# A change to a kernel

A Trainium2 kernel in raw Bass. Each change is traced through the code before it is run; then its result is given, and at the end why.

## The inputs

From the reference program:

~~~python
D_MODEL = 1024
BATCH = 1
SEQ = 256
DEPTH = 2
DEC_BATCH = 8
DEC_SEQ = 8
PAST_LEN = 2048
PAGE_SIZE = 128
GDN_HEADS = 4
GDN_DK = 128
GDN_DV = 128
CONV_W = 4
HG_HEADS = 4
HG_DK = 128
HG_DV = 128
RET_HEADS = 4
RET_DK = 128
RET_DV = 256
ROPE_BASE = 10000.0
D_FF = 4 * D_MODEL
CHUNK = 64
EPS = 1e-6
GDN_QK = GDN_HEADS * GDN_DK
GDN_V = GDN_HEADS * GDN_DV
GDN_CONV_DIM = 2 * GDN_QK + GDN_V
HG_K = HG_HEADS * HG_DK
HG_V = HG_HEADS * HG_DV
RET_K = RET_HEADS * RET_DK
RET_V = RET_HEADS * RET_DV
SPLITS = (GDN_CONV_DIM, GDN_V, GDN_HEADS, GDN_HEADS, HG_K, HG_K, HG_V, HG_V, RET_K, RET_K, RET_V, RET_V, D_MODEL, D_MODEL, D_MODEL)
N_IN = GDN_CONV_DIM + GDN_V + 2 * GDN_HEADS + 2 * HG_K + 2 * HG_V + 2 * RET_K + 2 * RET_V + 3 * D_MODEL
kernel_name = "hybrid_gdn_hgrn2_retention_decoder_step"
_drawn_inputs = setup_inputs
def setup_inputs(seed: int = 0) -> dict:
    key = jax.random.key(seed)
    ks = jax.random.split(key, 24)
    def nrm(k, shape, scale):
        return scale * jax.random.normal(k, shape, jnp.float32)
    dt = jnp.exp(jax.random.uniform(ks[9], (DEPTH, GDN_HEADS), jnp.float32, math.log(1e-3), math.log(1e-1)))
    return {
        "x_prompt": nrm(ks[0], (BATCH, SEQ, D_MODEL), 1.0),
        "x_sample": nrm(ks[1], (DEC_BATCH, DEC_SEQ, D_MODEL), 1.0),
        "state_gdn": nrm(ks[2], (DEPTH, DEC_BATCH, GDN_HEADS, GDN_DK, GDN_DV), 0.3),
        "state_gdn_conv": nrm(ks[3], (DEPTH, DEC_BATCH, CONV_W - 1, GDN_CONV_DIM), 1.0),
        "state_hgrn": nrm(ks[4], (DEPTH, DEC_BATCH, HG_HEADS, HG_DK, HG_DV), 0.3),
        "state_ret": nrm(ks[5], (DEPTH, DEC_BATCH, RET_HEADS, RET_DK, RET_DV), 1.0),
        "norm_mix": 1.0 + nrm(ks[6], (DEPTH, D_MODEL), 0.02),
        "norm_ffn": 1.0 + nrm(ks[7], (DEPTH, D_MODEL), 0.02),
        "norm_final": 1.0 + nrm(ks[8], (D_MODEL,), 0.02),
        "w_in": nrm(ks[10], (DEPTH, D_MODEL, N_IN), D_MODEL ** -0.5),
        "gdn_conv": nrm(ks[11], (DEPTH, CONV_W, GDN_CONV_DIM), 0.5),
        "gdn_a_log": jnp.log(jax.random.uniform(ks[12], (DEPTH, GDN_HEADS), jnp.float32, 1.0, 16.0)),
        "gdn_dt_bias": dt + jnp.log(-jnp.expm1(-dt)),
        "gdn_norm": 1.0 + nrm(ks[13], (DEPTH, GDN_DV), 0.02),
        "hgrn_lb": nrm(ks[14], (DEPTH, HG_K), 0.5),
        "hgrn_norm": 1.0 + nrm(ks[15], (DEPTH, HG_DV), 0.02),
        "w_br_gdn": nrm(ks[16], (DEPTH, GDN_V, D_MODEL), GDN_V ** -0.5),
        "w_br_hgrn": nrm(ks[17], (DEPTH, HG_V, D_MODEL), HG_V ** -0.5),
        "w_br_ret": nrm(ks[18], (DEPTH, RET_V, D_MODEL), RET_V ** -0.5),
        "w_out": nrm(ks[19], (DEPTH, D_MODEL, D_MODEL), D_MODEL ** -0.5),
        "w_up": nrm(ks[20], (DEPTH, D_MODEL, D_FF), D_MODEL ** -0.5),
        "w_down": nrm(ks[21], (DEPTH, D_FF, D_MODEL), D_FF ** -0.5),
    }
def setup_inputs(seed=0):
    import zlib
    import numpy as np
    out = dict(_drawn_inputs(seed))
    spreads = {}
    factors = {'norm_final': 27.067, 'gdn_norm': 52.542, 'hgrn_norm': 61.431, 'norm_ffn': 4.675}
    for name, (base, spread) in spreads.items():
        noise = np.random.default_rng([zlib.crc32(name.encode()), seed]).standard_normal(out[name].shape)
        drawn = base * np.exp(spread * noise) if base else spread * noise
        out[name] = __import__('jax').numpy.asarray(drawn.astype(out[name].dtype))
    for name, factor in factors.items():
        out[name] = (out[name] * factor).astype(out[name].dtype)
    return out
~~~

## The kernel

This version passes the check below. Parts that the changes do not touch are left out, as marked.

~~~python
import math
from contextlib import ExitStack
import numpy as np
import concourse.bass as bass
from concourse import mybir
from concourse.alu_op_type import AluOpType as ALU
ACT = mybir.ActivationFunctionType
F32 = mybir.dt.float32
U8 = mybir.dt.uint8
P = 128
DEPTH = 2
D = 1024
KT = D // P
SEQ, SB, ST = 256, 8, 8
T = SEQ + SB * ST
HEADS = 4
DV_RET = 256
# ... lines 18 to 20 left out
CHUNKS = ((0, P), (P, P), (SEQ, SB * ST))
SAMPLE = 2
HIST = 3
RAW_P = HIST + SEQ
RAW_S = HIST + ST
RAW = RAW_P + SB * RAW_S
CONV = RAW - HIST
LEVELS = (1, 2, 4, 8, 16, 32, 64)
# ... lines 29 to 40 stand in the diff
BA_COLUMN = 2048
PAR = {}
# ... lines 43 to 55 left out
def shape_constants():
# ... lines 57 to 68 left out
    half = P // 2
# ... lines 70 to 92 left out
    for lv, h in enumerate(LEVELS):
        pair = (i[:, None] // (2 * h)) == (i[None, :] // (2 * h))
        up = pair & (i[:, None] % (2 * h) < h) & (i[None, :] % (2 * h) >= h)
# ... lines 96 to 99 left out
UNITS = []
UNIT_AT = {}
# ... lines 102 to 108 left out
for _kind, _slots, _tiles in (
# ... lines 110 to 112 left out
        ("g_c", ["g_c0", "g_c1"], 4), ("gate_b", ["gate_b0", "gate_b1"], 4), ("br_b", ["br_b"], 8),
        ("gate_c", ["gate_c0", "gate_c1"], 4), ("br_c", ["br_c0", "br_c1"], 4), ("out", ["out0", "out1"], 4),
# ... lines 115 to 124 stand in the diff
TEMP_ORDER = {u: n for n, u in enumerate(TEMP_UNITS)}
SILU_NO = {u: n for n, u in enumerate(u for u in TEMP_UNITS if UNITS[u][0] in SILU_KINDS)}
ROT_NO = {u: n for n, u in enumerate(u for u in TEMP_UNITS if UNITS[u][0] not in SILU_KINDS)}
EXP_BOUND = 1e18
TABLE_SET = "natural_log_exp_and_others"
# ... lines 130 to 136 stand in the diff
    for item, w in zip(core, slack):
        out.append(item)
        sum_ += w
        upto = int(sum_ * len(units) / sum(slack) + 0.5)
        out += units[done:upto]
        done = upto
    return out + units[done:]
def levels_of(c):
    return 3 if c == SAMPLE else 7
GDN_CORE = []
for _c in range(3):
    GDN_CORE += [("g_bc", _c), ("g_gram", _c)]
    for _lv in range(1, levels_of(_c)):
# ... lines 150 to 156 stand in the diff
    for _lv in range(levels_of(_c)):
        if _lv + 1 < levels_of(_c):
# ... lines 159 to 171 stand in the diff
        out += [item] + ([("square", norm, m - 1)] if m else [])
    return out + [("square", norm, len(units) - 1), ("rms", norm)]
GDN_TAIL = [("g_s", _h) for _h in range(HEADS)]
SCHEDULE = ([("scale", 0)] + _raw[0:4] + [("conv", 0)] + _raw[4:8] + [("silu", 0), ("conv", 1)] + _raw[8:12]
            + merge([("silu", 1), ("conv", 2)] + [("l2", m) for m in range(8)] + [("silu", 2)], unit_list("f_b", "z_a"))
            + unit_list("ba") + [("ba",)]
# ... lines 178 to 186 stand in the diff
def nth(*item):
    return STAGE_NO[item] + 1
def trunk(nc, x_in, wpack, wba, par_in, nfin_in, lbd_in, const_in, mask_in, st_conv, st_gdn, st_hg, st_ret,
          y_out, o_conv, o_gdn_p, o_hg_p, o_ret_p, o_gdn_s, o_hg_s, o_ret_s):
# ... lines 191 to 206 stand in the diff
        act = arena[:, RAWN:RAWN + 12 * T].rearrange("p (m t) -> p m t", m=12)
        _o = RAWN + 12 * T
        zA = arena[:, _o:_o + 4 * T].rearrange("p (m t) -> p m t", m=4)
        _o += 4 * T
        newc = arena[:, _o:_o + 324].rearrange("p (m b t) -> p m b t", m=12, b=9)
# ... lines 212 to 229 stand in the diff
        temp = sb("temp", [P, 2, T])
        hist = temp[:, :, :].rearrange("p a t -> p (a t)")[:, 0:288]
        cst = sb("cst", [P, NCONST])
        masks = sb("masks", [P, 15, P], U8)
        parAll = sb("parAll", [P, DEPTH, NPAR])
# ... lines 235 to 241 stand in the diff
        eg = sb("eg", [P, 4, P])
        DT = sb("DT", [P, 4, P])
# ... lines 244 to 257 left out
        _tail = [arena[:, 8192 + 1024 * i:8192 + 1024 * i + 1024] for i in range(2)]
        _own = [sst[:, i].rearrange("p b v -> p (b v)") for i in range(2)]
# ... lines 260 to 265 stand in the diff
        def K(i):
            return ps[:, BANKS + i, :]
# ... lines 268 to 288 left out
        def chunk(ap, c):
            t0, n = CHUNKS[c]
# ... lines 291 to 296 left out
            return ap.rearrange("p m (b t) -> p m b t", b=SB)
        def blocks(ap, half):
# ... lines 299 to 311 stand in the diff
        wba_loaded = sem("wba_loaded")
        conv_ready = sem("conv_ready")
# ... lines 314 to 349 left out
        g_gated = sem("g_gated")
# ... lines 351 to 380 left out
        h_gated = sem("h_gated")
# ... lines 382 to 395 left out
        r_gated = sem("r_gated")
# ... lines 397 to 409 left out
        merged_added = sem("merged_added")
        hid_ready = sem("hid_ready")
        conv_out = sem("conv_out")
        gdn_out = sem("gdn_out")
# ... lines 414 to 416 left out
        ret_moved = [sem(f"ret_moved{i}") for i in range(8)]
# ... lines 418 to 426 left out
        def unit_no(u):
            return u + 1
        def bank_no(u):
            return u // BANKS + 1
        with nc.Block() as block:
            @block.sync
            def _(sp):
# ... lines 434 to 439 left out
                for s in range(AHEAD):
                    sp.dma_start(ring[:, s, :], wpack[0, s]).then_inc(slots_ahead, 16)
                sp.wait_ge(slots_ahead, 16 * AHEAD)
            @block.tensor
            def _(pe):
                pe.wait_ge(x_squared, 1)
# ... lines 446 to 449 left out
            def _(pool):
# ... lines 451 to 456 stand in the diff
                dve.wait_ge(loaded, 96)
# ... lines 458 to 473 left out
                nc.vector.tensor_tensor(llb, m, lbt[:, 8:12], ALU.subtract).then_inc(dve_seq, 1)
# ... lines 475 to 482 left out
            def _(a):
# ... lines 484 to 490 stand in the diff
                nc.scalar.activation(lbt[:, 8:12], lbt[:, 16:20], ACT.Abs).then_inc(act_seq, 1)
                a.wait_ge(act_seq, s(act_seq))
                nc.scalar.activation(lbt[:, 8:12], lbt[:, 8:12], ACT.Exp, scale=-1.0).then_inc(act_seq, 1)
# ... lines 494 to 496 left out
                nc.scalar.activation(rs[:], K(0)[:, 0:T], ACT.Ln, bias=C("eps"), scale=1.0 / D).then_inc(act_seq, 1)
# ... lines 498 to 500 left out
        def clear_semaphores():
            with nc.Block() as block:
                @block.gpsimd
                def _(pool):
# ... lines 505 to 508 left out
        with nc.Fori(0, DEPTH) as layer:
            with nc.Block() as block:
                @block.sync
# ... lines 512 to 582 stand in the diff
                            last = mm(K4(bank, rows, n_out)[:, hd, :], lhs(hd), rhs(hd), start=True, stop=True)
                        return last
                    for item in SCHEDULE:
# ... lines 586 to 588 left out
                        elif kind == "square":
                            norm, m = args
                            pe.wait_ge(x_squared, nth(*item))
# ... lines 592 to 829 left out
                def _(a):
# ... lines 831 to 837 left out
                    def rsqrt_of(out, src, scale, bias=None):
                        fn(out, src, ACT.Ln, bias=C("eps"), scale=scale).then_inc(act_seq, 1)
                        a.wait_ge(act_seq, s(act_seq))
# ... lines 841 to 847 stand in the diff
                            if m == 0:
                                a.wait_ge(unit_done, unit_no(UNIT_AT["gate_c", 7] if norm else UNIT_AT["up", 31]))
                            fn(h[:, m, :], x[:, m, :], ACT.Square).then_inc(x_squared, 1)
                        elif kind == "rms":
                            a.wait_ge(sumsq_ready, nth(*item))
                            rsqrt_of(rs[:], K(0)[:, 0:T], 1.0 / D).then_inc(rms_ready, 1)
                        elif kind == "unit":
# ... lines 855 to 861 stand in the diff
                                fn(raw[:, i, HIST:RAW_P], bank[:, 0:SEQ], ACT.Copy).then_inc(act_seq, 1)
                                a.wait_ge(act_seq, s(act_seq))
                                fn(raw[:, i, RAW_P:].rearrange("p (b t) -> p b t", b=SB)[:, :, HIST:],
                                               bank[:, SEQ:T].rearrange("p (b t) -> p b t", b=SB), ACT.Copy).then_inc(bank_read[u % BANKS], 1)
                                a.wait_ge(bank_read[u % BANKS], bank_no(u))
# ... lines 867 to 882 stand in the diff
                                    before = TEMP_UNITS[j - 2]
                                    if before in SILU_NO:
                                        a.wait_ge(bank_read[before % BANKS], bank_no(before))
                                    else:
                                        a.wait_ge(temp_used, ROT_NO[before] + 1)
                                if k in SILU_KINDS:
                                    fn(temp[:, j % 2, :], bank[:, 0:T], ACT.Exp, scale=-1.0).then_inc(temp_ready, 1)
# ... lines 890 to 1072 left out
                def _(dve):
                    v = Steps()
                    tt, ts, stt = nc.vector.tensor_tensor, nc.vector.tensor_scalar, nc.vector.scalar_tensor_tensor
                    nc.vector.tensor_copy(par[:], parAll[:, bass.ds(layer, 1), :].rearrange("p a n -> p (a n)")).then_inc(par_ready, 1)
# ... lines 1077 to 1080 left out
                        return tt(S3[:, 4:8, :], S3[:, 4:8, :], hi, ALU.add)
                    def fourb(ap):
# ... lines 1083 to 1096 stand in the diff
                            bank = ps[:, u % BANKS, :]
                            if k == "ba":
                                dve.wait_ge(unit_done, unit_no(u))
                                nc.vector.tensor_copy(bab[:, 0:2, :], bank[:, 0:16].rearrange("p (c n) -> p c n", c=2)).then_inc(dve_seq, 1)
                                dve.wait_ge(dve_seq, v(dve_seq))
                                nc.vector.tensor_copy(bab[0:64, 2, :], bank[0:64, 16:24]).then_inc(bank_read[u % BANKS], 1)
                                dve.wait_ge(bank_read[u % BANKS], bank_no(u))
                            elif k in SILU_KINDS:
# ... lines 1105 to 1113 left out
                                dst = {"z_a": zA, "z_b": zB, "q_b": qB, "g_c": gC}[k][:, i, :]
# ... lines 1115 to 1117 left out
                            elif k in ("q_c", "k_c"):
# ... lines 1119 to 1123 left out
                                dst = (qC if k == "q_c" else kC)[:, i, :]
# ... lines 1125 to 1380 left out
                        elif kind == "r_o":
# ... lines 1382 to 1385 left out
                            for hd in range(HEADS):
                                Sh = S_ret[:, hd * DV_RET:(hd + 1) * DV_RET]
                                src = K((4, 0)[hd // 2])[:, (hd % 2) * DV_RET:(hd % 2 + 1) * DV_RET]
# ... lines 1389 to 1418 left out
                def _(pool):
                    pl = Steps()
# ... lines 1421 to 1429 left out
                            .then_inc(hg_moved[i], 16)
                    def store_ret(i):
# ... lines 1432 to 1453 stand in the diff
                                pool.wait_ge(bank_read[u % BANKS], bank_no(u))
                                tt(merged[:, i, :], merged[:, i, :], gate[:, i, :], ALU.add).then_inc(merged_added, 1)
# ... lines 1456 to 1463 stand in the diff
                            if g < 2:
                                sqr = (kB, zB)[g]
                                part = act[:, 4 * g:4 * g + 4, :]
                                tt(sqr[:], part, part, ALU.mult).then_inc(l2sq_ready, 1)
                            else:
                                for b in range(9):
                                    o = SEQ if b == 0 else RAW_P + RAW_S * (b - 1) + ST
                                    nc.gpsimd.tensor_copy(newc[:, :, b, :], raw[:, :, o:o + HIST]).then_inc(pool_seq, 1)
                                    pool.wait_ge(pool_seq, pl(pool_seq))
# ... lines 1473 to 1621 left out
        with nc.Block() as block:
            @block.vector
            def _(dve):
# ... lines 1625 to 1628 left out
            def _(sp):
# ... lines 1630 to 1636 left out
def _slots(w, k_tiles):
    return w.reshape(k_tiles, P, -1).transpose(1, 0, 2).reshape(P, -1)
def kernel(**inputs):
# ... lines 1640 to 1645 left out
    def features(z):
        z = z.reshape(z.shape[:-1] + (-1, P))
# ... lines 1648 to 1667 stand in the diff
        s, e = PAR[name]
# ... lines 1669 to 1676 left out
    lb = features(a["hgrn_lb"])
# ... lines 1678 to 1684 stand in the diff
        "st_gdn": _np.ascontiguousarray(a["state_gdn"].transpose(0, 3, 2, 1, 4).reshape(DEPTH, P, 4096)),
# ... lines 1686 to 1690 left out
    args = [nc.dram_tensor("d_" + k, z.shape, _mybir.dt.from_np(z.dtype), kind="ExternalInput").ap() for k, z in arrays.items()]
# ... lines 1692 to 1703 left out
    return tuple(_np.ascontiguousarray(z) for z in out)
~~~

## The check

Each version is built for the chip and then run in the instruction-level simulator with its race detector on. The run must end, and the outputs must be finite and agree with the reference within bounds. A version can fail by a data race, a semaphore race, a deadlock, NaN or inf, wrong values, a read of memory that it has not written, or a refusal by the build. The simulator fills memory that was never written with NaN and refuses most reads of bytes that still belong to an earlier tile.

## Change 1, to the kernel above

~~~diff
--- before.py
+++ after.py
@@ -29,12 +29,15 @@
 DIAG = 7
 NEG_BIG = -1e30
 SLOT = 4096
-RING = 3
-AHEAD = 2
+PIECE = SLOT // 4
+RING = 6
+AHEAD = 4
+SPLIT_RING = 3
 SLOT_NAMES = (["q_a", "k_a", "v_a", "f_b", "z_a", "q_b", "i_b", "z_b", "gate_a0", "gate_a1", "br_a", "q_c", "k_c",
                "v_c0", "v_c1", "g_c0", "g_c1", "gate_b0", "gate_b1", "br_b", "gate_c0", "gate_c1", "br_c0", "br_c1",
                "out0", "out1"] + [f"up{i}" for i in range(8)] + [f"down{i}" for i in range(8)])
 NSLOT = len(SLOT_NAMES)
+NPIECE = 4 * NSLOT
 W_IN_COLUMN = {"q_a": 0, "k_a": 512, "v_a": 1024, "z_a": 1536, "q_b": 2056, "f_b": 2568, "i_b": 3080, "z_b": 3592,
                "q_c": 4104, "k_c": 4616, "v_c0": 5128, "v_c1": 5640, "g_c0": 6152, "g_c1": 6664,
                "gate_a0": 7176, "gate_a1": 7688, "gate_b0": 8200, "gate_b1": 8712, "gate_c0": 9224, "gate_c1": 9736}
@@ -115,10 +118,27 @@
         ("up", [f"up{i}" for i in range(8)], 4), ("down", [f"down{i}" for i in range(8)], 1)):
     _units(_kind, _slots, _tiles)
 NU = len(UNITS)
-LAST_UNIT = {}
+TOKEN_MAJOR = ("i_b", "v_c")
+PIECES_OF = {}
+PIECE_END = {}
+_parts = 0
 for _u, (_k, _s, _m, _i) in enumerate(UNITS):
-    if _s is not None:
-        LAST_UNIT[_s] = _u
+    if _s is None:
+        PIECES_OF[_u] = []
+    elif _k in TOKEN_MAJOR:
+        PIECES_OF[_u] = [4 * _s + _q for _q in ((0, 1), (2,), (3,))[_m]]
+    elif _k == "down":
+        PIECES_OF[_u] = [4 * _s + _q for _q in range(4)]
+    elif _k in ("br_a", "br_b"):
+        PIECES_OF[_u] = [4 * _s + _m // 2]
+    else:
+        PIECES_OF[_u] = [4 * _s + _m]
+    for _p in PIECES_OF[_u]:
+        if (_k == "down" or _k in TOKEN_MAJOR) and _p % 4 < 3:
+            _parts += 1
+            PIECE_END[_p] = ("part", _parts, _u)
+        else:
+            PIECE_END[_p] = ("unit", _u, _u)
 BANKS = 3
 SILU_KINDS = ("z_a", "q_b", "z_b", "g_c")
 TEMP_UNITS = [u for u, x in enumerate(UNITS) if x[0] in SILU_KINDS + ("q_c", "k_c")]
@@ -130,7 +150,7 @@
 def unit_list(*kinds):
     return [("unit", u) for u, x in enumerate(UNITS) if x[0] in kinds]
 SLACK = {"g_bc": 4.0, "g_gram": 3.0, "g_p": 0.8, "g_z": 1.2, "g_s": 0.5, "h_m": 0.7, "h_l": 0.3, "r_s": 0.5, "l2": 0.3,
-         "conv": 3.0, "silu": 3.0}
+         "conv": 3.0, "silu": 3.0, "z_split": 0.0}
 def merge(core, units):
     slack = [SLACK.get(item[0], 1.0) for item in core]
     out, done, sum_ = [], 0, 0.0
@@ -150,7 +170,7 @@
         GDN_CORE += [("g_p", _c, _lv), ("g_z", _c, _lv)]
     GDN_CORE += [("g_ks", _c)] if _c else []
     GDN_CORE += [("g_ks2", _c)] if _c == SAMPLE else []
-    GDN_CORE += [("g_v", _c), ("g_o", _c), ("g_n", _c)]
+    GDN_CORE += [("g_v", _c), ("g_o", _c), ("g_n", _c), ("z_split", "a", _c)]
 HG_CORE = []
 for _c in range(3):
     HG_CORE += [("h_e", _c), ("h_l", _c, 0), ("h_t", _c)]
@@ -159,13 +179,18 @@
             HG_CORE.append(("h_l", _c, _lv + 1))
         HG_CORE.append(("h_m", _c, _lv))
     HG_CORE += [("h_o", _c)] if _c != SAMPLE else [("h_s", h) for h in range(HEADS)]
-    HG_CORE.append(("h_n", _c))
+    HG_CORE += [("h_n", _c), ("z_split", "b", _c)]
 RET_CORE = []
 for _c in range(3):
     RET_CORE += [("r_a", _c)]
     RET_CORE += [("r_o", _c)] if _c != SAMPLE else [("r_s", p) for p in range(2 * HEADS)]
-    RET_CORE += [("r_n", _c)]
+    RET_CORE += [("r_n", _c)] + ([("z_split", "c", i) for i in range(3)] if _c == SAMPLE else [])
 _raw = unit_list("raw")
+def one_behind(units, kind):
+    out = []
+    for m, item in enumerate(units):
+        out += [item] + ([(kind, m - 1)] if m else [])
+    return out + [(kind, len(units) - 1)]
 def with_squares(units, norm):
     out = []
     for m, item in enumerate(units):
@@ -178,9 +203,23 @@
             + merge(GDN_CORE, unit_list("q_b", "i_b", "z_b", "gate_a"))
             + [("h_f",)] + GDN_TAIL + unit_list("br_a")
             + merge(HG_CORE, unit_list("q_c", "k_c", "v_c", "g_c", "gate_b")) + unit_list("br_b")
-            + merge(RET_CORE, unit_list("gate_c")) + unit_list("br_c")
+            + merge(RET_CORE, unit_list("gate_c")) + one_behind(unit_list("br_c"), "m_split")
             + with_squares(unit_list("out"), 1) + [("scale", 1)]
-            + unit_list("up") + with_squares(unit_list("down"), 0))
+            + one_behind(unit_list("up"), "hid_split") + with_squares(unit_list("down"), 0))
+def with_splits(schedule):
+    before, after = {}, {}
+    for p in range(SPLIT_RING, NPIECE):
+        kind, _, u = PIECE_END[p - SPLIT_RING]
+        part_of_down = kind == "part" and UNITS[u][0] == "down"
+        (before if part_of_down else after).setdefault(u, []).append(("split", p))
+    out = [("split", 0)]
+    for item in schedule:
+        u = item[1] if item[0] == "unit" else None
+        out += before.get(u, []) + [item] + after.get(u, [])
+        if item == ("scale", 0):
+            out += [("split", p) for p in range(1, SPLIT_RING)]
+    return out
+SCHEDULE = with_splits(SCHEDULE)
 STAGE_NO = {}
 for _item in SCHEDULE:
     STAGE_NO[_item] = sum(1 for x in STAGE_NO if x[0] == _item[0])
@@ -191,16 +230,26 @@
     with ExitStack() as ctx:
         def sb(name, shape, dt=F32):
             return ctx.enter_context(nc.sbuf_tensor(name, shape, dt))
+        single_pass = {}
+        def sb_split(name, shape):
+            at = (nc.sbuf_base + 31) // 32 * 32
+            z = sb(name, shape)
+            single_pass[name] = nc.alloc_sbuf_tensor_at(name + "_r32", shape, mybir.dt.float32r, offset=at)
+            return z
         all_sems = []
         def sem(name):
             s = ctx.enter_context(nc.semaphore(name))
             all_sems.append(s)
             return s
-        ring = sb("ring", [P, RING, SLOT])
+        ring = sb_split("ring", [P, RING, PIECE])
+        w_high = sb_split("w_high", [P, SPLIT_RING, PIECE])
         x = sb("x", [P, KT, T])
-        h = sb("h", [P, KT, T])
+        h_pad = sb_split("h_low", [P, KT * T + 64])
+        h = h_pad[:, 0:KT * T].rearrange("p (m t) -> p m t", m=KT)
+        h_high_pad = sb_split("h_high", [P, KT * T + 64])
+        h_high = h_high_pad[:, 0:KT * T].rearrange("p (m t) -> p m t", m=KT)
         HID = 32 * T
-        arena = sb("arena", [P, HID])
+        arena = sb_split("arena", [P, HID])
         hid = arena[:, 0:32 * T].rearrange("p (m t) -> p m t", m=32)
         RAWN = 12 * RAW
         raw = arena[:, 0:RAWN].rearrange("p (m t) -> p m t", m=12)
@@ -212,18 +261,20 @@
         gstate = arena[:, 0:4096].rearrange("p (h b v) -> p h b v", h=4, b=8)
         qC = arena[:, 0:4 * T].rearrange("p (m t) -> p m t", m=4)
         kC = arena[:, 4 * T:8 * T].rearrange("p (m t) -> p m t", m=4)
+        gC_high = arena[:, 0:8 * T].rearrange("p (m t) -> p m t", m=8)
+        zA_high = act[:, 8:12, :]
         gC = arena[:, 8 * T:16 * T].rearrange("p (m t) -> p m t", m=8)
         vC = arena[:, 16 * T:16 * T + 3072].rearrange("p (c v) -> p c v", c=3)
-        merged = sb("merged", [P, KT, T])
-        gate = sb("gate", [P, KT, T])
+        merged = sb_split("merged", [P, KT, T])
+        gate = sb_split("gate", [P, KT, T])
         mflat = merged[:, :, :].rearrange("p m t -> p (m t)")
         gflat = gate[:, :, :].rearrange("p m t -> p (m t)")
         CV = gflat[:, 0:4 * CONV].rearrange("p (m t) -> p m t", m=4)
         CE = mflat[:, 0:4 * CONV].rearrange("p (m t) -> p m t", m=4)
-        fB = sb("fB", [P, 4, T])
-        qB = sb("qB", [P, 4, T])
-        kB = sb("kB", [P, 4, T])
-        zB = sb("zB", [P, 4, T])
+        fB = sb_split("fB", [P, 4, T])
+        qB = sb_split("qB", [P, 4, T])
+        kB = sb_split("kB", [P, 4, T])
+        zB = sb_split("zB", [P, 4, T])
         iB = sb("iB", [P, 3, 512])
         t1, t2 = act[:, 0:4, :], act[:, 4:8, :]
         l2buf = lambda m: (kB, zB)[m // 4][:, m % 4, :]
@@ -235,7 +286,8 @@
         par = sb("par", [P, NPAR])
         nfin = sb("nfin", [P, KT])
         lb2 = sb("lb2", [P, DEPTH, HEADS])
-        wbaT = sb("wbaT", [P, 64])
+        wbaT = sb_split("wbaT", [P, 64])
+        wba_high = sb_split("wba_high", [P, 64])
         lbt = temp[:, 0, :]
         small = sb("small", [P, 160])
         rs = sb("rs", [P, T])
@@ -260,6 +312,14 @@
         _after = [z[:, :, :].rearrange("p m t -> p (m t)")[:, 0:1024] for z in (qB, kB, fB, zB)]
         hg_piece = _own + _tail
         ret_piece = _tail + _own + _after
+        _hid_high = [(0, gate), (8, merged), (16, qB), (20, kB), (24, fB), (28, zB)]
+        def hid_high(i):
+            start, z = [x for x in _hid_high if x[0] <= i][-1]
+            return z[:, i - start, :]
+        def r32(ap):
+            return bass.AP(single_pass[ap.tensor.name], ap.offset, ap.ap)
+        def high(ap):
+            return r32(ap).bitcast(F32)
         def by_seq(piece):
             return piece.rearrange("p (b v) -> p b v", b=SB)
         ps = ctx.enter_context(nc.psum_tensor("ps", [P, 8, 512], F32))
@@ -299,13 +359,19 @@
             return ap.rearrange("p h (k t) -> p h k t", t=2 * half)
         loaded = sem("inputs_loaded")
         slot_in = [sem(f"slot{i}_loaded") for i in range(RING)]
+        w_high_ready, w_split = sem("w_high_ready"), sem("w_split")
+        piece_used = sem("piece_used")
         unit_done = sem("unit_done")
         bank_read = [sem(f"bank{i}_read") for i in range(BANKS)]
         act_seq, dve_seq, pool_seq = sem("act_seq"), sem("dve_seq"), sem("pool_seq")
         x_squared = sem("x_squared")
         sumsq_ready = sem("sumsq_ready")
         rms_ready = sem("rms_ready")
-        h_ready = sem("h_ready")
+        h_scaled, h_high_ready, h_ready = sem("h_scaled"), sem("h_high_ready"), sem("h_ready")
+        z_high_ready, z_split = sem("z_high_ready"), sem("z_split")
+        merged_high_ready, merged_ready = sem("merged_high_ready"), sem("merged_ready")
+        hid_squared, hid_high_ready = sem("hid_squared"), sem("hid_high_ready")
+        wba_high_ready, wba_ready = sem("wba_high_ready"), sem("wba_ready")
         hist_loaded = sem("hist_loaded")
         hist_placed = sem("hist_placed")
         par_ready = sem("par_ready")
@@ -451,6 +517,9 @@
                 pl = Steps()
                 nc.gpsimd.memset(small[:], 0.0).then_inc(pool_seq, 1)
                 pool.wait_ge(pool_seq, pl(pool_seq))
+                for z in (h_pad, h_high_pad):
+                    nc.gpsimd.memset(high(z[:, KT * T:]), 0.0).then_inc(pool_seq, 1)
+                    pool.wait_ge(pool_seq, pl(pool_seq))
             @block.vector
             def _(dve):
                 v = Steps()
@@ -484,7 +553,7 @@
                 s = Steps()
                 a.preload_act_table_set(TABLE_SET)
                 a.wait_ge(loaded, 96)
-                nc.scalar.activation(h[:], x[:], ACT.Square).then_inc(x_squared, 1)
+                nc.scalar.activation(h, x[:], ACT.Square).then_inc(x_squared, 1)
                 a.wait_ge(f_temp2, 1)
                 nc.scalar.activation(lbt[:, 4:8], lbt[:, 16:20], ACT.Exp).then_inc(act_seq, 1)
                 a.wait_ge(act_seq, s(act_seq))
@@ -512,71 +581,100 @@
                 def _(sp):
                     sp.dma_start(wbaT[:], wba[bass.ds(layer, 1)].rearrange("a p n -> (a p) n")) \
                         .then_inc(wba_loaded, 16)
-                    for s in range(AHEAD, NSLOT):
+                    for s in range(AHEAD, NPIECE):
                         if s >= RING:
-                            sp.wait_ge(unit_done, LAST_UNIT[s - RING] + 1)
+                            end, number, _ = PIECE_END[s - RING]
+                            if end == "unit":
+                                sp.wait_ge(unit_done, unit_no(number))
+                            else:
+                                sp.wait_ge(piece_used, number)
                         sp.dma_start(ring[:, s % RING, :], wpack[bass.ds(layer, 1), s].rearrange("a p n -> (a p) n")) \
                             .then_inc(slot_in[s % RING], 16)
                     for s in range(AHEAD):
-                        sp.wait_ge(unit_done, LAST_UNIT[NSLOT + s - RING] + 1)
+                        end, number, _ = PIECE_END[NPIECE + s - RING]
+                        if end == "unit":
+                            sp.wait_ge(unit_done, unit_no(number))
+                        else:
+                            sp.wait_ge(piece_used, number)
                         sp.dma_start(ring[:, s, :], wpack[bass.ds(DEPTH - 1 - layer, 1), s].rearrange("a p n -> (a p) n")) \
                             .then_inc(slots_ahead, 16)
                     sp.wait_ge(slots_ahead, 16 * AHEAD)
                 @block.tensor
                 def _(pe):
                     mm = nc.tensor.matmul
+                    def product(out, w, x_, start, stop):
+                        mm(out, r32(w[0]), r32(x_[0]), start=start, stop=False)
+                        mm(out, r32(w[0]), r32(x_[1]), start=False, stop=False)
+                        return mm(out, r32(w[1]), r32(x_[0]), start=False, stop=stop)
+                    def parts(p):
+                        return (w_high[:, p % SPLIT_RING, :],
+                                ring[:, p % RING, :])
+                    def tokens(kt, t0):
+                        return (h_high_pad[:, kt * T + t0:kt * T + t0 + P], h_pad[:, kt * T + t0:kt * T + t0 + P])
                     def unit(u):
                         kind, slot, m, k = UNITS[u]
                         bank = ps[:, u % BANKS, :]
+                        if kind in TOKEN_MAJOR:
+                            if m == 0:
+                                for w in range(u, u + BANKS):
+                                    pe.wait_ge(bank_read[w % BANKS], w // BANKS)
+                            for p in PIECES_OF[u]:
+                                pe.wait_ge(w_split, p + 1)
+                                wp = [z.rearrange("p (k n) -> p k n", k=2) for z in parts(p)]
+                                for c, (t0, n) in enumerate(CHUNKS):
+                                    for q in range(2):
+                                        kt = 2 * (p % 4) + q
+                                        last = product(ps[:, (u - m + c) % BANKS, :], tokens(kt, t0), [z[:, q, :] for z in wp],
+                                                       kt == 0, kt == KT - 1)
+                                    if p % 4 == 3:
+                                        last.then_inc(unit_done, 1)
+                                if p % 4 < 3:
+                                    last.then_inc(piece_used, 1)
+                            return
                         if u >= BANKS:
                             pe.wait_ge(bank_read[u % BANKS], u // BANKS)
-                        if slot is not None:
-                            if slot >= AHEAD:
-                                pe.wait_ge(slot_in[slot % RING], 16 * (slot // RING + (slot % RING >= AHEAD)))
-                            w = ring[:, slot % RING, :]
                         if kind == "ba":
-                            pe.wait_ge(wba_loaded, 16)
-                            wb = wbaT[:].rearrange("p (k n) -> p k n", k=KT)
+                            pe.wait_ge(wba_ready, 1)
+                            wb = [z[:].rearrange("p (k n) -> p k n", k=KT) for z in (wba_high, wbaT)]
                             for c, (t0, n) in enumerate(CHUNKS):
                                 for kt in range(KT):
-                                    last = mm(bank[0:n, 8 * c:8 * c + 8], h[:, kt, t0:t0 + n], wb[:, kt, :],
-                                              start=(kt == 0), stop=(kt == KT - 1))
+                                    last = product(bank[:, 8 * c:8 * c + 8], tokens(kt, t0), [z[:, kt, :] for z in wb],
+                                                   kt == 0, kt == KT - 1)
                             last.then_inc(unit_done, 1)
                             return
-                        if kind in ("i_b", "v_c"):
-                            t0, n = CHUNKS[m]
-                            w3 = w.rearrange("p (k n) -> p k n", k=KT)
-                            for kt in range(KT):
-                                last = mm(bank[0:n, :], h[:, kt, t0:t0 + n], w3[:, kt, :],
-                                          start=(kt == 0), stop=(kt == KT - 1))
-                            last.then_inc(unit_done, 1)
-                            return
-                        nk, src = KT, h
+                        src_high, src_low = h_high, h
                         if kind == "br_a":
-                            nk, src = 4, zA
-                            pe.wait_ge(g_gated, 3)
+                            src_high, src_low = zA_high, zA
+                            pe.wait_ge(z_split, 3)
                         elif kind == "br_b":
-                            nk, src = 4, zB
-                            pe.wait_ge(h_gated, 3)
+                            src_high, src_low = fB, zB
+                            pe.wait_ge(z_split, 6)
                         elif kind == "br_c":
-                            src = gC
-                            pe.wait_ge(r_gated, 3)
-                        elif kind == "out":
-                            src = merged
-                            pe.wait_ge(merged_added, 2 * KT)
-                        elif kind == "down":
-                            nk, src = 32, hid
-                            pe.wait_ge(hid_ready, 32)
-                        elif kind == "up":
-                            ready = KT
-                        else:
-                            ready = 0
-                        w3 = w.rearrange("p (k n) -> p k n", k=nk)
-                        for kt in range(nk):
-                            if src is h:
-                                pe.wait_ge(h_ready, ready + kt + 1)
-                            last = mm(bank[:, 0:T], w3[:, kt, m * P:(m + 1) * P], src[:, kt, :],
-                                      start=(kt == 0), stop=(kt == nk - 1))
+                            src_high, src_low = gC_high, gC
+                            pe.wait_ge(z_split, 9)
+                        per_piece = 4 if kind in ("br_a", "br_b") else 8
+                        for j, p in enumerate(PIECES_OF[u]):
+                            pe.wait_ge(w_split, p + 1)
+                            start = PIECE // 2 * (m % 2) if per_piece == 4 else 0
+                            wp = [z[:, start:start + per_piece * P].rearrange("p (k n) -> p k n", k=per_piece) for z in parts(p)]
+                            for q in range(per_piece):
+                                kt = 8 * j + q
+                                if kind == "out":
+                                    pe.wait_ge(merged_ready, kt + 1)
+                                elif kind == "down":
+                                    pe.wait_ge(hid_ready, kt + 1)
+                                elif src_low is h:
+                                    pe.wait_ge(h_ready, (KT if kind == "up" else 0) + kt + 1)
+                                if kind == "out":
+                                    act_parts = (gate[:, kt, :], merged[:, kt, :])
+                                elif kind == "down":
+                                    act_parts = (hid_high(kt), hid[:, kt, :])
+                                else:
+                                    act_parts = (src_high[:, kt, :], src_low[:, kt, :])
+                                last = product(bank[:, 0:T], [z[:, q, :] for z in wp], act_parts, kt == 0,
+                                               j == len(PIECES_OF[u]) - 1 and q == per_piece - 1)
+                            if j < len(PIECES_OF[u]) - 1:
+                                last.then_inc(piece_used, 1)
                         last.then_inc(unit_done, 1)
                     def four(bank, n_out, lhs, rhs, rows):
                         for hd in range(HEADS):
@@ -841,7 +939,49 @@
                         return fn(out, out, ACT.Exp, scale=-0.5, bias=C("zero") if bias is None else bias)
                     for item in SCHEDULE:
                         kind, args = item[0], item[1:]
-                        if kind == "square":
+                        if kind == "split":
+                            p = args[0]
+                            place = p % RING
+                            if p >= AHEAD:
+                                a.wait_ge(slot_in[place], 16 * (p // RING + (place >= AHEAD)))
+                            if p >= SPLIT_RING:
+                                end, number, _ = PIECE_END[p - SPLIT_RING]
+                                if end == "unit":
+                                    a.wait_ge(unit_done, unit_no(number))
+                                else:
+                                    a.wait_ge(piece_used, number)
+                            w = ring[:, place, :]
+                            fn(r32(w_high[:, p % SPLIT_RING, :]), w, ACT.Copy).then_inc(w_high_ready, 1)
+                        elif kind == "scale":
+                            if args[0] == 1:
+                                a.wait_ge(unit_done, unit_no(UNIT_AT["gate_c", 7]))
+                            for kt in range(KT):
+                                a.wait_ge(h_scaled, KT * args[0] + kt + 1)
+                                fn(r32(h_high[:, kt, :]), h[:, kt, :], ACT.Copy).then_inc(h_high_ready, 1)
+                            if args[0] == 0:
+                                a.wait_ge(wba_loaded, 16)
+                                fn(r32(wba_high[:]), wbaT[:], ACT.Copy).then_inc(wba_high_ready, 1)
+                        elif kind == "z_split":
+                            br, c = args
+                            t0, n = CHUNKS[c]
+                            if br == "a":
+                                a.wait_ge(g_gated, c + 1)
+                            elif br == "b":
+                                a.wait_ge(h_gated, c + 1)
+                            else:
+                                a.wait_ge(r_gated, c + 1)
+                            z, z_high = {"a": (zA, zA_high), "b": (zB, fB), "c": (gC, gC_high)}[br]
+                            fn(r32(z_high[:, :, t0:t0 + n]), z[:, :, t0:t0 + n], ACT.Copy).then_inc(z_high_ready, 1)
+                        elif kind == "m_split":
+                            a.wait_ge(merged_added, KT + args[0] + 1)
+                            fn(r32(gate[:, args[0], :]), merged[:, args[0], :], ACT.Copy).then_inc(merged_high_ready, 1)
+                        elif kind == "hid_split":
+                            i = args[0]
+                            a.wait_ge(hid_squared, i + 1)
+                            if i >= 16 and i % 4 == 0:
+                                a.wait_ge(ret_moved[4 + (i - 16) // 4], 32)
+                            fn(r32(hid_high(i)), hid[:, i, :], ACT.Copy).then_inc(hid_high_ready, 1)
+                        elif kind == "square":
                             norm, m = args
                             u = UNIT_AT["out" if norm else "down", m]
                             a.wait_ge(bank_read[u % BANKS], bank_no(u))
@@ -855,7 +995,7 @@
                             u = args[0]
                             k, slot, m, i = UNITS[u]
                             bank = ps[:, u % BANKS, :]
-                            if k in ("raw", "f_b", "i_b", "v_c", "gate_a", "gate_b", "gate_c", "up", "q_c", "k_c") \
+                            if k in ("raw", "f_b", "gate_a", "gate_b", "gate_c", "up", "q_c", "k_c") \
                                     or k in SILU_KINDS:
                                 a.wait_ge(unit_done, unit_no(u))
                             if k == "raw":
@@ -867,16 +1007,16 @@
                             elif k == "f_b":
                                 fn(fB[:, i, :], bank[:, 0:T], ACT.Copy).then_inc(bank_read[u % BANKS], 1)
                                 a.wait_ge(bank_read[u % BANKS], bank_no(u))
-                            elif k == "i_b":
-                                n = CHUNKS[m][1]
-                                fn(iB[0:n, m, :], bank[0:n, :], ACT.Copy).then_inc(bank_read[u % BANKS], 1)
-                                a.wait_ge(bank_read[u % BANKS], bank_no(u))
-                            elif k == "v_c":
-                                n, half = CHUNKS[m][1], i // 3
-                                a.wait_ge(unit_done, unit_no(UNIT_AT["br_a", 7]))
-                                a.wait_ge(gdn_out, 32)
-                                fn(vC[0:n, m, 512 * half:512 * half + 512], bank[0:n, :], ACT.Copy).then_inc(bank_read[u % BANKS], 1)
-                                a.wait_ge(bank_read[u % BANKS], bank_no(u))
+                            elif k in TOKEN_MAJOR and m == 2:
+                                if k == "v_c":
+                                    a.wait_ge(gdn_out, 32)
+                                half = i // 3
+                                for c, (t0, n) in enumerate(CHUNKS):
+                                    w = u - 2 + c
+                                    a.wait_ge(unit_done, unit_no(w))
+                                    dst = iB[0:n, c, :] if k == "i_b" else vC[0:n, c, 512 * half:512 * half + 512]
+                                    fn(dst, ps[0:n, w % BANKS, :], ACT.Copy).then_inc(bank_read[w % BANKS], 1)
+                                    a.wait_ge(bank_read[w % BANKS], bank_no(w))
                             elif k in SILU_KINDS or k in ("q_c", "k_c"):
                                 j = TEMP_ORDER[u]
                                 if j >= 2:
@@ -1083,14 +1223,26 @@
                         return ap.rearrange("p (b v) -> p b v", b=4)
                     for item in SCHEDULE:
                         kind, args = item[0], item[1:]
-                        if kind == "scale":
+                        if kind == "split":
+                            p = args[0]
+                            dve.wait_ge(w_high_ready, p + 1)
+                            w = ring[:, p % RING, :]
+                            tt(r32(w), w, high(w_high[:, p % SPLIT_RING, :]), ALU.subtract).then_inc(w_split, 1)
+                        elif kind == "hid_split":
+                            i = args[0]
+                            dve.wait_ge(hid_high_ready, i + 1)
+                            tt(r32(hid[:, i, :]), hid[:, i, :], high(hid_high(i)), ALU.subtract).then_inc(hid_ready, 1)
+                        elif kind == "scale":
                             norm = args[0]
                             if norm:
                                 dve.wait_ge(rms_ready, 1)
                                 dve.wait_ge(sumsq_ready, 1)
                             for kt in range(KT):
                                 stt(h[:, kt, :], x[:, kt, :], Q("nf" if norm else "nm", kt), rs[:], ALU.mult, ALU.mult) \
-                                    .then_inc(h_ready, 1)
+                                    .then_inc(h_scaled, 1)
+                            if norm == 0:
+                                dve.wait_ge(wba_high_ready, 1)
+                                tt(r32(wbaT[:]), wbaT[:], high(wba_high[:]), ALU.subtract).then_inc(wba_ready, 1)
                         elif kind == "unit":
                             u = args[0]
                             k, slot, m, i = UNITS[u]
@@ -1432,22 +1584,39 @@
                         pool.wait_ge(r_sst, i + 1)
                         pool.dma_start(o_ret_s[bass.ds(layer, 1), i].rearrange("a p n -> (a p) n"), ret_piece[i]) \
                             .then_inc(ret_moved[i], 16)
+                    def fill_history():
+                        nc.gpsimd.memset(raw[:, :, 0:HIST], 0.0).then_inc(hist_placed, 1)
+                        pool.wait_ge(hist_placed, pl(hist_placed))
+                        pool.wait_ge(hist_loaded, 16)
+                        for b in range(SB):
+                            o = RAW_P + RAW_S * b
+                            last = nc.gpsimd.tensor_copy(raw[:, :, o:o + HIST],
+                                                         hist.rearrange("p (m b t) -> p m b t", m=12, b=SB)[:, :, b, :])
+                            if b < SB - 1:
+                                last.then_inc(pool_seq, 1)
+                                pool.wait_ge(pool_seq, pl(pool_seq))
+                        last.then_inc(hist_placed, 1)
+                        pool.wait_ge(hist_placed, pl(hist_placed))
                     pool.dma_start(hist, per_layer(st_conv)).then_inc(hist_loaded, 16)
-                    nc.gpsimd.memset(raw[:, :, 0:HIST], 0.0).then_inc(hist_placed, 1)
-                    pool.wait_ge(hist_placed, pl(hist_placed))
-                    pool.wait_ge(hist_loaded, 16)
-                    for b in range(SB):
-                        o = RAW_P + RAW_S * b
-                        last = nc.gpsimd.tensor_copy(raw[:, :, o:o + HIST],
-                                                     hist.rearrange("p (m b t) -> p m b t", m=12, b=SB)[:, :, b, :])
-                        if b < SB - 1:
-                            last.then_inc(pool_seq, 1)
-                            pool.wait_ge(pool_seq, pl(pool_seq))
-                    last.then_inc(hist_placed, 1)
-                    pool.wait_ge(hist_placed, pl(hist_placed))
                     for item in SCHEDULE:
                         kind, args = item[0], item[1:]
-                        if kind == "unit":
+                        if kind == "scale":
+                            for kt in range(KT):
+                                pool.wait_ge(h_high_ready, KT * args[0] + kt + 1)
+                                tt(r32(h[:, kt, :]), h[:, kt, :], high(h_high[:, kt, :]), ALU.subtract).then_inc(h_ready, 1)
+                            if args[0] == 0:
+                                fill_history()
+                        elif kind == "z_split":
+                            br, c = args
+                            t0, n = CHUNKS[c]
+                            z, z_high = {"a": (zA, zA_high), "b": (zB, fB), "c": (gC, gC_high)}[br]
+                            pool.wait_ge(z_high_ready, "abc".index(br) * 3 + c + 1)
+                            tt(r32(z[:, :, t0:t0 + n]), z[:, :, t0:t0 + n], high(z_high[:, :, t0:t0 + n]), ALU.subtract).then_inc(z_split, 1)
+                        elif kind == "m_split":
+                            i = args[0]
+                            pool.wait_ge(merged_high_ready, i + 1)
+                            tt(r32(merged[:, i, :]), merged[:, i, :], high(gate[:, i, :]), ALU.subtract).then_inc(merged_ready, 1)
+                        elif kind == "unit":
                             u = args[0]
                             k, slot, m, i = UNITS[u]
                             if k in ("br_b", "br_c"):
@@ -1456,8 +1625,7 @@
                                 pool.wait_ge(merged_added, pl(merged_added))
                             elif k == "up":
                                 pool.wait_ge(bank_read[u % BANKS], bank_no(u))
-                                tt(hid[:, i, :], hid[:, i, :], hid[:, i, :], ALU.mult).then_inc(hid_ready, 1)
-                                pool.wait_ge(hid_ready, pl(hid_ready))
+                                tt(hid[:, i, :], hid[:, i, :], hid[:, i, :], ALU.mult).then_inc(hid_squared, 1)
                         elif kind == "silu":
                             g = args[0]
                             pool.wait_ge(silu_ready, g + 1)
@@ -1648,20 +1816,23 @@
         return _np.moveaxis(z, -1, 0)
     x = _np.concatenate([a["x_prompt"].reshape(SEQ, D), a["x_sample"].reshape(SB * ST, D)])
     pack = _np.empty((DEPTH, NSLOT, P, SLOT), f)
+    def by_tile(z, n):
+        return _slots(z, n).reshape(P, n, -1, P).transpose(0, 2, 1, 3).reshape(P, SLOT)
     for l in range(DEPTH):
         for s, name in enumerate(SLOT_NAMES):
             if name in W_IN_COLUMN:
                 c = W_IN_COLUMN[name]
-                pack[l, s] = _slots(a["w_in"][l][:, c:c + 512], 8)
+                w = a["w_in"][l][:, c:c + 512]
+                pack[l, s] = _slots(w, 8) if name in ("i_b", "v_c0", "v_c1") else by_tile(w, 8)
             elif name in ("br_a", "br_b"):
-                pack[l, s] = _slots(a["w_br_gdn" if name == "br_a" else "w_br_hgrn"][l], 4)
+                pack[l, s] = by_tile(a["w_br_gdn" if name == "br_a" else "w_br_hgrn"][l], 4)
             elif name.startswith("down"):
                 i = int(name[4:])
                 pack[l, s] = _slots(a["w_down"][l][:, P * i:P * i + P], 32)
             else:
                 i = int(name[-1])
                 w = {"b": "w_br_ret", "o": "w_out", "u": "w_up"}[name[0]]
-                pack[l, s] = _slots(a[w][l][:, 512 * i:512 * i + 512], 8)
+                pack[l, s] = by_tile(a[w][l][:, 512 * i:512 * i + 512], 8)
     wba = _np.stack([_slots(a["w_in"][l][:, BA_COLUMN:BA_COLUMN + 8], 8) for l in range(DEPTH)])
     par = _np.zeros((P, DEPTH, NPAR), f)
     def put(name, z):
@@ -1678,7 +1849,7 @@
     const, mask = shape_constants()
     arrays = {
         "x_in": _np.ascontiguousarray(x.T.reshape(KT, P, T).transpose(1, 0, 2)),
-        "wpack": pack, "wba": wba, "par": par, "nfin": _np.ascontiguousarray(features(a["norm_final"])),
+        "wpack": _np.ascontiguousarray(pack.reshape(DEPTH, NSLOT, P, 4, PIECE).transpose(0, 1, 3, 2, 4)).reshape(DEPTH, NPIECE, P, PIECE), "wba": wba, "par": par, "nfin": _np.ascontiguousarray(features(a["norm_final"])),
         "lb": _np.ascontiguousarray(lb), "const_in": const, "mask_in": mask,
         "st_conv": _np.ascontiguousarray(
             a["state_gdn_conv"].reshape(DEPTH, SB, HIST, 12, P).transpose(0, 4, 3, 1, 2).reshape(DEPTH, P, 288)),
~~~

### Trace

1. The diff, hunk by hunk.
- Constants: `PIECE = SLOT // 4`, `RING = 6`, `AHEAD = 4`, `SPLIT_RING = 3`, `NPIECE`.
- `LAST_UNIT` becomes `PIECES_OF` and `PIECE_END`.
- `SCHEDULE` gains `split`, `z_split`, `m_split`, `hid_split`.
- SBUF: `sb_split` adds a float32r alias at the same bytes; `w_high`, `h_high`, `wba_high` are new; `h` gets a 64-column pad; `zA_high`, `gC_high`, `hid_high` reuse old buffers.
- Semaphores: `w_high_ready`, `w_split`, `piece_used`, `h_scaled`, `z_split`, `merged_ready`, `hid_squared` and others.
- Pool zeroes the pads; SP streams pieces; PE issues three products per tile; `i_b` and `v_c` keep three banks open.
- ACT rounds the high parts; DVE and Pool subtract; `fill_history` moves after scale 0; the host pack is by tile.

2. Space. `KT*T` = 2560. In floats: ring 12288 becomes 6144 plus `w_high` 3072, which is -3072; `h` grows 64; `h_high` adds 2624; `wba_high` adds 64. The net is -320 floats. The aliases take explicit offsets, with `at` rounded to 32 bytes. Space shrinks.

3. Ring counts. `SLOT_NAMES` has 42 entries, so `NPIECE` = 168, and 168 % 6 = 0. Piece 4: place 4, wait 16*(0+1). Piece 6: place 0, wait 16*(1+0), its first `slot_in` increment. Piece 167: place 5, wait 16*(27+1); place 5 got pieces 5, 11 ... 167, 28 loads. The closing prefetch for s=0 waits on `PIECE_END[162]`, and 162 % 6 = 0. Counts and places agree. A place's next load follows PE's use, hence ACT's wait, so no two loads overlap on one `slot_in` semaphore.

4. `w_high`. Does ACT overwrite `w_high[p % 3]` while it is read? It waits for the end of piece p-3. PE reached that after `w_split`, so DVE had read it. DVE then writes the low part over `ring` in place, after `w_high_ready`, so after ACT's read of those bytes. Ordered.

5. Deadlock among splits, raw units. Order: split 0, scale 0, splits 1 and 2, unit 0, split 3. ACT in scale 0 waits for `h_scaled` from DVE, which DVE posts before waiting for `wba_high_ready`. Pool posts `h_ready` before `fill_history`. PE's unit 0 needs `w_split` 1. No cycle.

6. Token-major unit, slot s. Unit m=0 uses pieces 4s and 4s+1, m=1 piece 4s+2, m=2 piece 4s+3. Split 4s+3 depends on part 4s, whose owner is m=0, so it stands after that unit and before m=2. Split 4s+4 depends on part 4s+1, also m=0. ACT does nothing at m=0 or 1, and evacuates all three banks at m=2. PE's m=0 waits for all three `bank_read`. On piece 3 each c increments `unit_done`, so numbers u, u+1, u+2 arrive in order. Part numbers follow u, as does `piece_used`. This closes.

7. `down`. One unit owns four pieces while `w_high` holds three. The split of 4s+3 must come during the unit, which is why `before` places splits 4s+3, 4s+4, 4s+5 ahead of the unit item on ACT and DVE. They wait on `piece_used`, which PE posts inside that unit. Split 4s+6 follows the unit and serves j=2 of the next. Split 4s+5 needs a ring load gated by piece 4s-1, already done. The order stays monotone in p, which `w_high_ready, p + 1` needs. For the first `down`, `hid_split` 31 precedes these items. No cycle.

8. PSUM. Three groups sit in three separate banks, each with one `start`. `ba` has three groups in one bank, but they run one after another; a later `start` clears bits and not data, as the Trainium skill states on PSUM. The sample group now writes 128 rows; only 64 are read.

9. Sample tokens. `tokens(kt, 256)` spans 128 columns, running 64 into tile kt+1, or for kt=7 into 2560..2623. Are those written? Pool's `memset` zeroes both pads in the first block. By `ba` and `i_b`, every `h` tile was waited for by the raw units. No NaN source there.

10. Reused buffers. `zA_high` is arena 6724..8003, the value third of `act`; chunk c is written after `g_gated` c+1. The removed wait on `br_a` 7 before `vC` (5120..8191) is implied: `unit_done` for a `v_c` unit counts past `br_a` on PE, whose matmuls complete in program order by the Trainium skill's TensorE page. `gC_high` covers `qC` and `kC`, and its three splits come only after the sample `r_n`. `gate[i]` is rewritten after `merged_added` 8+i+1, following Pool's read of that tile.

11. `hid_high`. Tiles 0..15 lie in `gate` and `merged`; the `up` matmul that leads to tile 0 follows every `out` matmul on PE. Tiles 16, 20, 24, 28 start `qB`, `kB`, `fB`, `zB`, and ACT waits for `ret_moved[4..7]` at 32, the same order as `_after`. Matches.

12. `fB` as the high half of `zB`. It must live until `br_b` ends, yet retention pieces are loaded there too. The loads' waits are in lines left out, so their order against `br_b` cannot be confirmed. On printed lines, Pool's `br_b` add waits for `bank_read`, so any load Pool issues later is safe.

13. Norms. `square` norm 1 writes `h` after `gate_c` 7. Scale 1's DVE waits `sumsq_ready` before overwriting `h`; ACT waits `gate_c` 7 before `h_high`; Pool subtracts after `h_high_ready`. `up` waits 8+kt+1. Ordered.

14. Moved history. `hist` lies in `temp`; the raw history columns do not meet ACT's raw writes at `HIST:`. `hist_placed` still totals two increments. The first later user of `temp` is a `z_a` unit, behind the conv stages. Conv's own wait is left out.

15. Pack. `by_tile(w, 8)` gives 1024 columns per tile, one piece. With n=4 a tile is 512, two per piece, and `start = PIECE // 2 * (m % 2)` selects it. `down` keeps 32 k-tiles, eight per piece. Token-major pieces hold two k-tiles of 512. Indices agree.

16. Operands. The subtracts write float32r views in SBUF from DVE and Pool, and no PSUM operand reaches Pool. Each matmul in `product` reads rounded views; the pad was written as F32 zeros under the alias, and the Trainium skill does not say whether a builder objects. Low-times-low is the only dropped product, a small error.

17. Weighing. No certain fault was found. The riskiest new access is the write of `fB` as `zB`'s high half against the retention loads; for the split itself, `PIECE_END` and the `before` placement close the cycle. The forecast is a pass, with doubt left for the float32r checks and the unseen load waits.

Verdict before the run: it passes the check (chance of passing: 73 in 100).

### Result

The version passed the check.

## Why change 1 passed

A near version read memory that it had not written, or went out of bounds:

~~~text
RuntimeError: Attempt to read data for sbuf tensor w_high (id: 8) accessed memory that's potentially conflicting with
  - w_high_r32_50 (line 237, 
~~~

From that version to this one:

~~~diff
--- before.py
+++ after.py
@@ -319,4 +319,6 @@
         def r32(ap):
             return bass.AP(single_pass[ap.tensor.name], ap.offset, ap.ap)
+        def high(ap):
+            return r32(ap).bitcast(F32)
         def by_seq(piece):
             return piece.rearrange("p (b v) -> p b v", b=SB)
@@ -517,5 +519,5 @@
                 pool.wait_ge(pool_seq, pl(pool_seq))
                 for z in (h_pad, h_high_pad):
-                    nc.gpsimd.memset(z[:, KT * T:], 0.0).then_inc(pool_seq, 1)
+                    nc.gpsimd.memset(high(z[:, KT * T:]), 0.0).then_inc(pool_seq, 1)
                     pool.wait_ge(pool_seq, pl(pool_seq))
             @block.vector
@@ -1226,9 +1228,9 @@
                             dve.wait_ge(w_high_ready, p + 1)
                             w = ring[:, p % RING, :]
-                            tt(r32(w), w, w_high[:, p % SPLIT_RING, :], ALU.subtract).then_inc(w_split, 1)
+                            tt(r32(w), w, high(w_high[:, p % SPLIT_RING, :]), ALU.subtract).then_inc(w_split, 1)
                         elif kind == "hid_split":
                             i = args[0]
                             dve.wait_ge(hid_high_ready, i + 1)
-                            tt(r32(hid[:, i, :]), hid[:, i, :], hid_high(i), ALU.subtract).then_inc(hid_ready, 1)
+                            tt(r32(hid[:, i, :]), hid[:, i, :], high(hid_high(i)), ALU.subtract).then_inc(hid_ready, 1)
                         elif kind == "scale":
                             norm = args[0]
@@ -1241,5 +1243,5 @@
                             if norm == 0:
                                 dve.wait_ge(wba_high_ready, 1)
-                                tt(r32(wbaT[:]), wbaT[:], wba_high[:], ALU.subtract).then_inc(wba_ready, 1)
+                                tt(r32(wbaT[:]), wbaT[:], high(wba_high[:]), ALU.subtract).then_inc(wba_ready, 1)
                         elif kind == "unit":
                             u = args[0]
@@ -1602,5 +1604,5 @@
                             for kt in range(KT):
                                 pool.wait_ge(h_high_ready, KT * args[0] + kt + 1)
-                                tt(r32(h[:, kt, :]), h[:, kt, :], h_high[:, kt, :], ALU.subtract).then_inc(h_ready, 1)
+                                tt(r32(h[:, kt, :]), h[:, kt, :], high(h_high[:, kt, :]), ALU.subtract).then_inc(h_ready, 1)
                             if args[0] == 0:
                                 fill_history()
@@ -1610,9 +1612,9 @@
                             z, z_high = {"a": (zA, zA_high), "b": (zB, fB), "c": (gC, gC_high)}[br]
                             pool.wait_ge(z_high_ready, "abc".index(br) * 3 + c + 1)
-                            tt(r32(z[:, :, t0:t0 + n]), z[:, :, t0:t0 + n], z_high[:, :, t0:t0 + n], ALU.subtract).then_inc(z_split, 1)
+                            tt(r32(z[:, :, t0:t0 + n]), z[:, :, t0:t0 + n], high(z_high[:, :, t0:t0 + n]), ALU.subtract).then_inc(z_split, 1)
                         elif kind == "m_split":
                             i = args[0]
                             pool.wait_ge(merged_high_ready, i + 1)
-                            tt(r32(merged[:, i, :]), merged[:, i, :], gate[:, i, :], ALU.subtract).then_inc(merged_ready, 1)
+                            tt(r32(merged[:, i, :]), merged[:, i, :], high(gate[:, i, :]), ALU.subtract).then_inc(merged_ready, 1)
                         elif kind == "unit":
                             u = args[0]
~~~

The riskiest point is that the same bytes carry two names. `sb_split` allocates `w_high` and lays a float32r tensor, `name + "_r32"`, at the same offset. ACT writes the rounded half through `fn(r32(w_high[:, p % SPLIT_RING, :]), w, ACT.Copy)`, so the bytes were last written under the alias.

The near version's DVE subtract read `w_high[:, p % SPLIT_RING, :]` under the plain name. Its message refuses a read of `w_high` that conflicts with `w_high_r32_50`. That subtract is the only printed read of `w_high` under its plain name, since PE takes it through `r32`. The wait `dve.wait_ge(w_high_ready, p + 1)` was already there, so order was not the fault.

The passing line reads `high(w_high[...])`. `high` returns `r32(ap).bitcast(F32)`, which stays on the alias tensor and only changes the dtype. The other subtracts and the pad `memset` got the same treatment; their failures in the near version are not run.

The left operands may keep plain names: `ring` was filled by a DMA, and `h[:, kt, :]` by DVE's `stt`, under those names. The rule comes from the check's description and the message.

The trace in hindsight. The forecast was right. The deciding check, however, was only half made: step 4 proved the order of ACT, DVE and PE on `w_high` but not the name under which DVE reads it. Step 16 came nearest, with the pad "written as F32 zeros under the alias", and left the builder's view open; the pass settles that for this checker. Steps 12 and 14 rested on left-out lines: the waits of the retention loads into `fB`, and conv's wait on the history. The run reported no race there, which says nothing about the chip. Steps 6 and 7, on the order of the splits, are borne out by the run ending.

To carry over. When a change lays a second tensor of another dtype over a buffer, check for every read, besides its semaphore, that it uses the name under which those bytes were last written; a bitcast of the alias keeps that name.
